# A change to a kernel

A Trainium2 kernel in raw Bass. Each change is traced through the code before it is run; then its result is given, and at the end why.

## The inputs

From the reference program:

~~~python
D_MODEL = 1024
BATCH = 1
SEQ = 256
DEPTH = 1
DEC_BATCH = 8
DEC_SEQ = 1
PAST_LEN = 2048
PAGE_SIZE = 128
HG_HEADS = 8
HG_KEY = 128
HG_VAL = D_MODEL // HG_HEADS
HG_KW = HG_HEADS * HG_KEY
HG_VW = HG_HEADS * HG_VAL
HG_CHUNK = 32
POOL_WINDOWS = (2, 4, 8, 16)
POOL_GROUPS = 4
POOL_W = D_MODEL
POOL_GW = POOL_W // POOL_GROUPS
POOL_BUF = 15
N_EXPERTS = 32
TOP_K = 4
D_FF = D_MODEL
SWIGLU_LIMIT = 7.0
SWIGLU_ALPHA = 1.702
MOE_BLOCK = 128
PLE_DIM = 256
EPS = 1e-6
IN_COLS = 2 * HG_KW + 2 * HG_VW + POOL_W + 2 * D_MODEL
kernel_name = "hgrn2_pool_gated_moe_ple_step"
_drawn_inputs = setup_inputs
def setup_inputs(seed: int = 0) -> dict:
    key = jax.random.key(seed)
    ks = iter(jax.random.split(key, 32))
    def nrm(shape, scale):
        return scale * jax.random.normal(next(ks), shape, jnp.float32)
    def gain(shape):
        return 1.0 + nrm(shape, 0.05)
    return {
        "x_prompt": nrm((BATCH, SEQ, D_MODEL), 1.0),
        "x_sample": nrm((DEC_BATCH, DEC_SEQ, D_MODEL), 1.0),
        "p_prompt": nrm((DEPTH, BATCH, SEQ, PLE_DIM), 1.0),
        "p_sample": nrm((DEPTH, DEC_BATCH, DEC_SEQ, PLE_DIM), 1.0),
        "state_hgrn": nrm((DEPTH, DEC_BATCH, HG_HEADS, HG_KEY, HG_VAL), 0.5),
        "state_pool": nrm((DEPTH, DEC_BATCH, POOL_BUF, POOL_W), 1.0),
        "g_mix": gain((DEPTH, D_MODEL)),
        "w_in": nrm((DEPTH, D_MODEL, IN_COLS), D_MODEL ** -0.5),
        "hg_lb_logits": nrm((DEPTH + 1, HG_KW), 0.1),
        "hg_norm": gain((DEPTH, HG_VAL)),
        "w_pool": nrm((DEPTH, POOL_GROUPS, POOL_GW, POOL_GW), POOL_GW ** -0.5),
        "pool_scale": gain((DEPTH, POOL_W)),
        "w_out": nrm((DEPTH, D_MODEL, D_MODEL), D_MODEL ** -0.5),
        "g_ffn": gain((DEPTH, D_MODEL)),
        "w_router": nrm((DEPTH, D_MODEL, N_EXPERTS), D_MODEL ** -0.5),
        "b_router": nrm((DEPTH, N_EXPERTS), 0.01),
        "w_gate": nrm((DEPTH, N_EXPERTS, D_MODEL, D_FF), D_MODEL ** -0.5),
        "b_gate": nrm((DEPTH, N_EXPERTS, D_FF), 0.01),
        "w_up": nrm((DEPTH, N_EXPERTS, D_MODEL, D_FF), D_MODEL ** -0.5),
        "b_up": nrm((DEPTH, N_EXPERTS, D_FF), 0.01),
        "w_down": nrm((DEPTH, N_EXPERTS, D_FF, D_MODEL), D_FF ** -0.5),
        "b_down": nrm((DEPTH, N_EXPERTS, D_MODEL), 0.01),
        "g_ple": gain((DEPTH, D_MODEL)),
        "w_ple_gate": nrm((DEPTH, D_MODEL, D_MODEL), D_MODEL ** -0.5),
        "w_ple_proj": nrm((DEPTH, PLE_DIM, D_MODEL), PLE_DIM ** -0.5),
        "g_final": gain((D_MODEL,)),
    }
def setup_inputs(seed=0):
    import zlib
    import numpy as np
    out = dict(_drawn_inputs(seed))
    spreads = {}
    factors = {'b_gate': 8.0, 'b_up': 8.0, 'b_down': 8.0, 'g_ple': 7.31}
    for name, (base, spread) in spreads.items():
        noise = np.random.default_rng([zlib.crc32(name.encode()), seed]).standard_normal(out[name].shape)
        drawn = base * np.exp(spread * noise) if base else spread * noise
        out[name] = __import__('jax').numpy.asarray(drawn.astype(out[name].dtype))
    for name, factor in factors.items():
        out[name] = (out[name] * factor).astype(out[name].dtype)
    return out
~~~

## The kernel

This version passes the check below. Parts that the changes do not touch are left out, as marked.

~~~python
from contextlib import ExitStack
import numpy as np
import concourse.bass as bass
from concourse import mybir
F32 = mybir.dt.float32
I32 = mybir.dt.int32
U32 = mybir.dt.uint32
ALU = mybir.AluOpType
ACT = mybir.ActivationFunctionType
AX_X = mybir.AxisListType.X
P = 128
D = 1024
SEQ = 256
NS = 8
T = SEQ + NS
TS = (P, P, NS)
NT = len(TS)
ORD = (2, 0, 1)
FRONT = (0, 2, 1)
KD = D // P
H = 8
CH = 32
# ... lines 23 to 25 left out
NE = 32
TOPK = 4
CAP = 64
NBLK = -(-T // CAP)
NTAB = NBLK * NE + 2
# ... lines 31 to 33 left out
FAR = 4096.0
# ... lines 35 to 38 left out
RING = 16
# ... lines 40 to 93 left out
def build(nc, x_prompt, x_sample, p_prompt, p_sample, state_hgrn, state_pool, g_mix, w_in,
# ... lines 95 to 100 left out
    drain_count, before = {}, {}
    seen, last = {"a": 0, "v": 0}, {}
    for name, bank, e in jobs:
        seen[e] += 1
        drain_count[name] = seen[e]
        before[name] = last.get(bank)
        last[bank] = name
    with ExitStack() as ctx:
        def sem(name):
            return ctx.enter_context(nc.semaphore(name))
        arena = ctx.enter_context(nc.sbuf_tensor("arena", [P, 53208], F32))
        bank = [ctx.enter_context(nc.psum_tensor(f"bank{n}", [P, HALF], F32)) for n in range(8)]
# ... lines 113 to 117 left out
        def view(start, floats, rows=P):
            return arena[0:rows, start:start + floats]
        R = take(NGRAN * GRAN)
        X = take(3 * D)
        HT = take(KD * T)
# ... lines 123 to 132 left out
        before_t = view(take(P), P)
        ones = view(take(P), P)
# ... lines 135 to 137 left out
        wr = view(take(KD * NE), KD * NE).rearrange("p (k e) -> p k e", k=KD)
# ... lines 139 to 145 left out
        br_b = view(take(NE), NE)
# ... lines 147 to 155 left out
        ks = view(take(64), 64).rearrange("p (h b) -> p h b", h=H)
# ... lines 157 to 164 left out
        hT = heads(HT)
# ... lines 166 to 199 left out
        bias_gu = view(V, HALF)
        bias_dd = view(V + HALF, HALF)
        xT_e = view(G12, D)
        y_sb = sig_sb = act_sb = view(G12 + D, D)
        g_sb = actT = view(TMP, D)
        u_sb = view(G0, D)
        comb = view(DM, T)
        slot_tab = view(HT, 3 * NTAB).rearrange("p (t c) -> p t c", t=3)
        wt_tab = view(HT + 3 * NTAB, 3 * NTAB).rearrange("p (t c) -> p t c", t=3)
        ohw = view(HT + 6 * NTAB, 3 * P).rearrange("p (t c) -> p t c", t=3)
        oh = view(HT + 6 * NTAB + 3 * P, 3 * P).rearrange("p (t c) -> p t c", t=3)
        esel = view(HT + 6 * NTAB + 6 * P, P)
        eis = view(HT + 6 * NTAB + 7 * P, NTAB)
        iota = view(take(P), P)
        def small(n, k=1):
            start = G12 + D + small.at
            small.at += 3 * n
            return view(start, 3 * n).rearrange("p (t c) -> p t c", t=3)
        small.at = 0
        lg, msk, wdn = (small(NE) for _ in range(3))
        hit = small(TOPK * NE).rearrange("p t (k e) -> p t k e", k=TOPK)
# ... lines 221 to 224 left out
        assert small.at <= D
        ptok = view(BAND + T, 3 * PLE).rearrange("p (t d) -> p t d", t=3)
        pT = [view(MASKS, T), view(BAND, T)]
        pps = [view(OG + t * D, D) for t in range(NT)]
# ... lines 229 to 241 left out
        s_x = [sem(f"x_tile{t}_loaded") for t in range(NT)]
# ... lines 243 to 268 left out
        s_rt = sem("router_vector_step")
        s_rta = sem("router_exponentials")
        s_oh = sem("token_selectors_ready")
# ... lines 272 to 290 left out
        s_xg = sem("gathered_rows_in_psum")
# ... lines 292 to 297 left out
        s_ys = sem("expert_output_in_sbuf")
        s_mix = sem("combined_slice_in_psum")
        s_mixed = sem("combined_slice_added_to_turned_x")
        s_esel = sem("expert_selector_ready")
# ... lines 302 to 307 stand in the diff
        s_stst = sem("prompt_state_stored")
        s_dloop = sem("vector_step_in_expert")
        s_sq3 = sem("squares_before_gate_summed")
# ... lines 311 to 324 left out
        def wait_drained(eng, name):
            eng.wait_ge(drained[drainer[name]], drain_count[name])
# ... lines 327 to 330 left out
        def lanes(t):
            return slice(0, TS[t])
        def toks(t):
            return slice(t * P, t * P + TS[t])
# ... lines 335 to 342 left out
        def halves(h):
            return slice(h * HALF, (h + 1) * HALF)
        def pieces(t):
            return range(2 if t < 2 else 4)
        def cols(t, n):
            return halves(n) if t < 2 else slice(n * 256, (n + 1) * 256)
# ... lines 349 to 351 left out
        def gate_cols(t, n):
            return slice(256 + 256 * n, 512 + 256 * n) if t == 1 and n > 0 else cols(t, n)
# ... lines 354 to 359 left out
        def turned_bank(name, dst, copy):
            _, t, half = name
            n = TS[t]
# ... lines 363 to 369 stand in the diff
        first_loads = [sum(place_of(a) == g for a in range(2 * NGRAN * PER) if a not in early) for g in range(RING)]
        last_loads = [sum(a % RING == g for a in range(2 * NGRAN, 2 * NGRAN * PER)) for g in range(RING)]
        block = ctx.enter_context(nc.Block())
        @block.sync
        def _(sp):
# ... lines 375 to 377 left out
            for c, (_, col) in enumerate(W_CHUNKS):
                if c >= NSLOT:
                    wait_filled(sp, last_use[c - NSLOT])
                for n in range(4 if c == 0 else 0):
                    ks_ = slice(2 * n, 2 * n + 2)
# ... lines 383 to 396 left out
            def load_twins(i, e, count):
                for at_ in range(count):
# ... lines 399 to 405 left out
            def load_ple(blocks):
                used = NGRAN * NE * blocks + 3
# ... lines 408 to 452 left out
            for j in range(2):
                for one in range(2):
                    at_ = 2 * NGRAN * PER - 2 + one
                    sp.wait_ge(s_used, 2 * NGRAN * (PAIRS - PER) + at_ + 3)
                    done = s_gr[at_ % RING] if j else s_half[one]
                    sp.dma_start(gran[at_ % RING][:, j, :], source(at_, NE - 2 * PER)[:, j, :]).then_inc(done, 16)
# ... lines 459 to 468 left out
        def _(pool):
            chain = [0]
            def step(ins):
                chain[0] += 1
                ins.then_inc(s_pool, 1)
                pool.wait_ge(s_pool, chain[0])
# ... lines 475 to 540 left out
            for r in range(4):
                rows = slice(r * NE, (r + 1) * NE)
                pool.dma_start(bias_gu[rows], (b_gate, b_up)[r // 2][0][:, halves(r % 2)]).then_inc(ld["bias"], 16)
                pool.dma_start(bias_dd[rows], b_down[0][:, halves(r % 2)]).then_inc(ld["bdown"], 16)
# ... lines 545 to 547 left out
            for r in range(4):
                rows = slice(r * NE, (r + 1) * NE)
                step(pool.tensor_copy(esel[rows].rearrange("p (e c) -> p e c", e=2),
                                      ident[rows, r * NE:r * NE + 2].unsqueeze(2).to_broadcast([NE, 2, CAP])))
            for r in range(4):
                rows = slice(r * NE, (r + 1) * NE)
                step(pool.tensor_copy(eis[rows, 0:NBLK * NE].rearrange("p (b e) -> p b e", e=NE),
                                      ident[rows, rows].unsqueeze(1).to_broadcast([NE, NBLK, NE])))
            pool.memset(eis[:, NBLK * NE:NTAB], 0.0).then_inc(s_esel, 1)
# ... lines 557 to 559 left out
            def finish(r1):
                for n, t in enumerate((0, 2, 1)):
# ... lines 562 to 564 left out
                    pool.tensor_tensor(s, s, power[lanes(t)], ALU.pow).then_inc(s_r3, 1)
                for t, first, n, parts_ in ((0, 12, 1, 2), (2, 14, 3, 1), (1, 16, 4, 3)):
# ... lines 567 to 574 left out
                    pool.tensor_tensor(s, s, power[lanes(t)], ALU.pow).then_inc(s_fin, 1)
# ... lines 576 to 580 left out
        def _(pe):
            def begin(name):
                if before[name]:
                    wait_drained(pe, before[name])
# ... lines 585 to 601 left out
            def keep_warm(n, out, width=256):
                for _ in range(n):
                    pe.matmul(out[:, 0:width], ident, x[:, 0, 0:width], start=True, stop=True)
            def wait_turned(tag, tiles=range(NT)):
# ... lines 606 to 740 left out
            for t in range(2):
                for half in range(2):
# ... lines 743 to 751 left out
                    for j in range(4):
                        h = 4 * half + j
                        for c in range(4):
                            n = 4 * t + c
                            if n > 0:
                                ins = pe.matmul(job_bank(name)[CH * c:CH * c + CH, j * P:(j + 1) * P],
                                                qh[:, h, n * CH:(n + 1) * CH], state[n][:, h, :], start=False, stop=True,
                                                skip_group_check=True, tile_position=(0, CH * c))
# ... lines 760 to 788 left out
            for c in range(KD):
                name, g = ("ypT", c), c // 2
                begin(name)
# ... lines 792 to 802 left out
            def product(tag, t, src, w, slices=KD):
                if t < 2:
                    for half in range(2):
                        name = (tag, t, half)
                        begin(name)
# ... lines 808 to 813 left out
                else:
                    begin((tag, 2, 0))
# ... lines 816 to 822 left out
            product("x1", 2, mT, wout)
            product("x1", 0, mT, wout)
            def merge_product(half, ks):
                name = ("x1", 1, half)
                for k in ks:
                    if k == 0:
                        begin(name)
# ... lines 830 to 833 left out
            def turn_x(t, half, n_used=0):
                for n in pieces(t)[2 * half:2 * half + 2] if t == 2 else (half,):
                    wait_drained(pe, ("x1", t, n))
                name, n = ("xq", t, half), TS[t]
                begin(name)
                for j, k in enumerate(range(4 * half, 4 * half + 4) if t < 2 else range(KD)):
                    if t == 2 and k == 4:
                        wait_drained(pe, ("x1", 2, 3))
# ... lines 842 to 846 left out
            def logits(out, t, ks):
                for k in ks:
                    for c in (0, 32, 64, 96)[:1 if t < 2 else 4]:
                        ins = pe.matmul(out[c:c + TS[t], t * NE:(t + 1) * NE], hT[:, k, toks(t)], wr[:, k, :],
                                        start=(k == 0), stop=(k == KD - 1), skip_group_check=True)
# ... lines 852 to 858 left out
            begin(("lg", 0))
            wait_drained(pe, ("xq", 2, 0))
            logits(bank[0], 2, range(KD))
# ... lines 862 to 897 stand in the diff
                for t in range(NT):
                    for r in range(4):
                        ins = pe.matmul(bank[5][r * NE:(r + 1) * NE, toks(t)], wdn[lanes(t), t, :],
                                        ident[lanes(t), lanes(t)], start=True, stop=True, tile_position=(0, r * NE))
                fill_done(ins, ("wT",))
            def down_bias(k):
                rows = slice(k // 4 * NE, (k // 4 + 1) * NE)
                pe.matmul(bank[4 + k % 4][:, 0:T], bias_dd[rows, k % 4:HALF:4], wT[rows, :], start=True,
                          stop=False, skip_group_check=True, tile_position=(rows.start, 0))
            def turn_x1(k):
                for t in range(NT):
                    pe.matmul(bank[4 + k % 4][:, toks(t)], x[lanes(t), t, k * P:(k + 1) * P], ident[lanes(t), lanes(t)],
                              start=(t == 0), stop=False, skip_group_check=True)
            def turn_embeddings():
                pe.wait_ge(ld["ptok"], 32)
                for k in range(2):
                    begin(("pT", k))
                    for t in range(NT):
# ... lines 916 to 922 stand in the diff
                for k in ks:
                    for t in range(2):
                        ins = pe.matmul(bank[banks[k // 2]][:, (k % 2) * P:(k % 2 + 1) * P], x[:, t, k * P:(k + 1) * P], oh[:, t, :],
                                        start=(k % 2 == 0 and t == 0), stop=False, skip_group_check=True)
                        if signal and k == 0 and t == 0:
                            ins.then_inc(signal, n_used)
            def gather_samples(halves_, banks):
                for j in range(2):
                    for r in [r for half in halves_ for r in (2 * half, 2 * half + 1)]:
                        rows = slice(32 * r, 32 * r + NS)
                        ins = pe.matmul(bank[banks[r]][:, j * P:(j + 1) * P], x[rows, 2, j * P:(j + 1) * P], oh[rows, 2, :],
                                        start=False, stop=True, skip_group_check=True, tile_position=(32 * r, 0))
                        if j == 1 and r % 2 == 1:
                            ins.then_inc(s_xg, 1)
# ... lines 937 to 941 left out
            def project(t, n):
                name = ("pp", t, n)
                begin(name)
# ... lines 945 to 950 left out
            def pair(i0, n, opening=False, late=False, biased=False, last=False, project_tiles=False, alone=False, twins=False,
# ... lines 952 to 973 left out
                            pe.wait_ge(s_gr[at_ % RING], (i0 - PAIRS) * (16 * 2 * NGRAN // RING) + 16 * (once + at_ // RING + 1))
                            yield gran[at_ % RING]
                def products(m, out, src, first, steps=range(4)):
# ... lines 977 to 985 stand in the diff
                            turn_weights()
                        if late and m == 1 and g == 3:
                            pe.wait_ge(s_mixed, 8 * (i + 1))
# ... lines 989 to 992 left out
                            project(2, 0)
                        if project_tiles and m == 1:
                            for half in ((), (0,), (1, 2), (3,))[g]:
# ... lines 996 to 1002 stand in the diff
                                for j in range(2):
                                    k = 2 * g + j
                                    for one in range(2):
                                        ins = pe.matmul(out[c][hp(one), :],
                                                        src[:, k * P + CAP * one:k * P + CAP * one + CAP],
# ... lines 1008 to 1020 left out
                        for j in range(2):
# ... lines 1022 to 1024 left out
                            for c in range(2):
                                if halved and j == 1 and c == 1:
                                    ins.then_inc(s_yh, 1)
                                for one in range(2):
                                    ins = pe.matmul(out[c][hp(one), :],
                                                    src[:, k * P + CAP * one:k * P + CAP * one + CAP],
                                                    w[one][:, j, halves(c)], start=(first and k == 0),
# ... lines 1032 to 1037 left out
                def biases(n_esel):
                    pe.wait_ge(s_esel, n_esel)
                    for r in range(4):
                        rows = slice(r * NE, (r + 1) * NE)
                        pe.matmul((GATE + UP)[r][:, :], esel[rows], bias_gu[rows], start=(r >= 2), stop=False,
                                  skip_group_check=(r < 2), tile_position=(r * NE, 0))
                def turn_combination(out):
                    pe.wait_ge(s_ohw, i + 1)
                    for t in range(NT):
                        ins = pe.transpose(out[:, toks(t)], ohw[lanes(t), t, :], ident[lanes(t), lanes(t)])
# ... lines 1048 to 1050 left out
                def next_gate_steps():
                    for g in range(3):
# ... lines 1053 to 1055 left out
                        for j in range(2):
                            k = 2 * g + j
                            for c in range(2):
                                for one in range(2):
                                    ins = pe.matmul(GATE[c][hp(one), :],
                                                    xT_e[:, k * P + CAP * one:k * P + CAP * one + CAP],
# ... lines 1062 to 1064 left out
                if opening:
                    for name in (("lg", 0), ("lg", 1), ("xq", 0, 0), ("x1", 1, 0), ("xq", 2, 0)):
# ... lines 1067 to 1069 left out
                    products(0, GATE, xT_e, True, range(3))
                    biases(i + 1)
                elif alone:
                    pe.wait_ge(s_xe, 2 * i + 1)
                    pe.wait_ge(s_mixed, 8 * (i + 1))
                    products(0, GATE, xT_e, True, range(3))
                    biases(i + 1)
                products(0, GATE, xT_e, False, range(3, 4)).then_inc(s_gate, 1)
                products(1, UP, xT_e, False).then_inc(s_up, 1)
                if not last:
# ... lines 1080 to 1083 left out
                    pe.wait_ge(s_oh, i + 2)
# ... lines 1085 to 1091 left out
                for c in range(2):
                    pe.wait_ge(s_actr, 2 * i + c + 1)
                    turn_half(AT, act_sb, c).then_inc(s_aT, 1)
# ... lines 1095 to 1100 left out
                def mix(ks, banks):
                    for k in ks:
# ... lines 1103 to 1107 left out
                        pe.matmul(out, y_sb[:, k * P:(k + 1) * P], comb, start=not (late or biased), stop=True,
                                  skip_group_check=True).then_inc(s_mix, 1)
# ... lines 1110 to 1116 left out
                else:
# ... lines 1118 to 1123 left out
                    if opening:
                        for name in (("wT",), ("rank",)):
# ... lines 1126 to 1134 left out
            def finish(r):
                blocks = NBLK if r else 1
                def turn_back(t):
                    pe.wait_ge(s_mixed, 8 * (blocks * PAIRS + 1))
                    for half in range(2):
                        name = ("xr" + r, t, half)
                        begin(name)
                        for j in range(4):
                            ins = pe.transpose(job_bank(name)[lanes(t), j * P:(j + 1) * P], xt[:, 4 * half + j, toks(t)], ident)
                        fill_done(ins, name)
                def gate(t, half):
                    name = ("pg" + r, t, half)
                    begin(name)
# ... lines 1148 to 1153 left out
                def first_gate(ks):
                    for k in ks:
# ... lines 1156 to 1160 left out
                        for half in range(2):
                            name = ("pg" + r, 0, half)
                            if k == 0:
                                begin(name)
# ... lines 1165 to 1173 left out
                turn_back(1)
                first_gate(range(6, KD))
                gate(2, 0)
                gate(1, 0)
# ... lines 1178 to 1188 stand in the diff
                for n in range(PER):
                    pair(PER * q, n, twins=True, next_twins=True)
            pair(LATE, 0, biased=True, twins=True, next_twins=True)
            pair(LATE, 1, late=True, twins=True, next_twins=True)
# ... lines 1193 to 1200 left out
            with pe.If(more > 0):
                pe.wait_ge(s_out, 64)
                pe.wait_ge(s_oh, PAIRS + 1)
                gather(range(KD), STEADY)
                gather_samples(range(2), STEADY)
# ... lines 1206 to 1212 left out
        def _(act):
# ... lines 1214 to 1216 left out
            def turned(tag, dst, tiles=range(NT)):
                for t in tiles:
# ... lines 1219 to 1223 left out
            def rms(s, n, done, lane=0):
                act.wait_ge(s_act, chain[0])
                act.activation(s, s, ACT.Sqrt, bias=eps[lane:lane + s.shape[0]], scale=1.0 / n).then_inc(done, 1)
# ... lines 1227 to 1229 left out
            def squares(scratch, count, tiles=range(NT)):
                for t in tiles:
                    if count == 0:
                        act.wait_ge(s_x[t], 16)
                    else:
                        wait_drained(act, ("x1", t, pieces(t)[-1]))
                    s = stat[lanes(t), 4 * count + t:4 * count + t + 1]
                    sum_squares(x[lanes(t), t, :], scratch(t)[lanes(t)], s)
# ... lines 1238 to 1362 left out
            ins.then_inc(s_xs, 1)
            squares(lambda t: xT_e, 1, (1,))
            act.activation(stat[:, 31:32], eps, ACT.Exp)
            act.wait_ge(s_rt, 3)
            act.activation(exw, exw, ACT.Exp).then_inc(s_rta, 1)
            def rows_in(i, c):
                act.wait_ge(s_xg, 2 * i + c + 1)
# ... lines 1370 to 1377 left out
            def times_gain(pairs, done):
                act.wait_ge(ld["gple"], 16)
                act.wait_ge(s_mixed, 8 * (pairs + 1))
                for k in range(KD):
                    act.activation(xT[:, k, :], xt[:, k, :], ACT.Copy, scale=gple[:, k:k + 1]).then_inc(done, 1)
# ... lines 1383 to 1410 left out
            def finish(r):
                first = 3 if r else 0
                def sum_x(t):
                    wait_drained(act, ("xr" + r, t, 1))
                    if t != ORD[1]:
                        act.wait_ge(s_sq3, first + (0, 2, 1)[t])
                    act.activation(sq[lanes(t)], xo[lanes(t), t, :], ACT.Square, scale=1.0 / 32,
                                   accum_out=stat[lanes(t), 8 + t:9 + t]).then_inc(s_sq3, 1)
                def gated(t, n):
# ... lines 1420 to 1422 left out
                    drain_done(act.activation(pgs[lanes(t), t, gate_cols(t, n)], gate_piece(r, t, n), ACT.Sigmoid,
                                              scale=stat[c:c + TS[t], 8 + t:9 + t]), name)
                def sum_final(t, n, c):
# ... lines 1426 to 1428 left out
                    if (t, n) == (0, 0):
                        act.wait_ge(s_sq3, first + 3)
                    else:
                        act.wait_ge(s_sqf, nth)
                    act.activation(sq[lanes(t), w], xo[lanes(t), t, w], ACT.Square, scale=1.0 / 32,
                                   accum_out=stat[lanes(t), c:c + 1]).then_inc(s_sqf, 1)
# ... lines 1435 to 1476 left out
        def _(dve):
            chain = [0]
            def step(ins):
                chain[0] += 1
                ins.then_inc(s_dve, 1)
                dve.wait_ge(s_dve, chain[0])
# ... lines 1483 to 1494 left out
            dve.tensor_reduce(stat[0:NS, 2:3], htok[0:NS, 2, :], AX_X, ALU.add).then_inc(s_sqs, 1)
            for n, t in enumerate(FRONT):
# ... lines 1497 to 1499 left out
                dve.tensor_scalar(htok[lanes(t), t, :], x[lanes(t), t, :], s, None, ALU.mult).then_inc(s_rows, 1)
# ... lines 1501 to 1609 left out
            for t in range(2):
                for half in range(2):
                    for c in range(4):
# ... lines 1613 to 1619 left out
                        for j in range(4):
                            h = 4 * half + j
                            ins = dve.scalar_tensor_tensor(state[n + 1][:, h, :], state[n][:, h, :],
                                                           ebl[:, h, n:n + 1], job_bank(name)[:, j * P:(j + 1) * P],
                                                           ALU.mult, ALU.add)
# ... lines 1625 to 1638 left out
            for g, w in enumerate(WINDOWS):
                two, src, shift = slice(2 * g, 2 * g + 2), uT[:, 2 * g:2 * g + 2], 1
                for n in range(g + 1):
                    lo = 2 * shift - 1
                    step(dve.tensor_tensor(sums[n % 2][:, :, lo:272], src[:, :, lo:272], src[:, :, lo - shift:272 - shift],
                                           ALU.add))
# ... lines 1645 to 1654 left out
            for g, w in enumerate(WINDOWS):
                two = slice(2 * g, 2 * g + 2)
                ins = dve.scalar_tensor_tensor(dT[:, two, SEQ:T], uT[:, two, 16 + SEQ:16 + T], 1.0 / w - 1.0,
                                               bank[3][:, 2 * g * NS:(2 * g + 2) * NS].rearrange("p (k b) -> p k b", k=2),
                                               ALU.mult, ALU.add)
# ... lines 1660 to 1662 left out
            for t in range(2):
                for half in range(2):
                    name, four = ("oT", t, half), slice(4 * half, 4 * half + 4)
# ... lines 1666 to 1669 left out
            for c in range(KD):
# ... lines 1671 to 1676 left out
                dve.tensor_tensor(mT[:, c, :], mT[:, c, :], gbT[:, c, :], ALU.add).then_inc(s_merged, 1)
            def add_to_x(tag, t, parts_=None):
                for n in parts_ or pieces(t):
                    name = (tag, t, n)
                    wait_filled(dve, name)
                    xs = half_by_fours(x[lanes(t), t, halves(n if t < 2 else n // 2)])
                    if t == 2:
                        xs = xs[:, 64 * (n % 2):64 * (n % 2) + 64, :]
                    drain_done(dve.tensor_tensor(xs, half_every_fourth(piece(name)), xs, ALU.add), name)
            def root(t):
                dve.wait_ge(s_sumsq, 3 + ORD.index(t) + 1)
                return dve.reciprocal(rinv[lanes(t), t:t + 1], stat[lanes(t), 4 + t:5 + t])
            rms, rinv = stat[:, 4:7], stat[:, 24:27]
            for t in (2, 0):
                add_to_x("x1", t)
# ... lines 1692 to 1694 left out
            def by_expert(rows):
                return rows.rearrange("p t (e c) -> p t e c", e=2)
            slots = iota[:, CAP:2 * CAP].unsqueeze(1).unsqueeze(1).to_broadcast([P, NT, 2, CAP])
            def select_tokens(i):
                mine = slot_tab[:, :, bass.ds(2 * i, 2)].unsqueeze(3).to_broadcast([P, NT, 2, CAP])
# ... lines 1700 to 1711 stand in the diff
                dve.tensor_tensor(by_expert(ohw), by_expert(oh), weight, ALU.mult).then_inc(s_ohw, 1)
            def select_experts(i):
                mine = eis[:, bass.ds(2 * i, 2)].unsqueeze(2).to_broadcast([P, 2, CAP])
                dve.tensor_copy(esel.rearrange("p (e c) -> p e c", e=2), mine).then_inc(s_esel, 1)
            def turned_x1(t, half):
                name, n = ("xq", t, half), TS[t]
                ks_ = slice(4 * half, 4 * half + 4) if t < 2 else slice(0, KD)
# ... lines 1719 to 1722 left out
            experts = iota[:, 0:NE].unsqueeze(1).to_broadcast([P, TOPK, NE])
            def choose(tiles):
                for t in tiles:
                    ins = dve.max(top[:, t, :], lg[:, t, :])
                step(ins)
                for t in tiles:
                    ins = dve.max_index(topi[:, t, :], top[:, t, :], lg[:, t, :])
                step(ins)
                for t in tiles:
                    ins = dve.tensor_copy(topf[:, t, :], topi[:, t, :])
                step(ins)
                for t in tiles:
                    ins = dve.tensor_tensor(hit[:, t], experts, topf[:, t, 0:TOPK].unsqueeze(2).to_broadcast(
                        [P, TOPK, NE]), ALU.is_equal)
                step(ins)
                for t in tiles:
                    ins = dve.tensor_reduce(msk[:, t, :], hit[:, t].rearrange("p k e -> p e k"), AX_X, ALU.add)
                ins.then_inc(s_rt, 1)
            def logits(c, t):
                rows = slice(c, c + TS[t])
                return dve.scalar_tensor_tensor(lg[rows, t, :], job_bank(("lg", t % 2))[rows, t * NE:(t + 1) * NE],
                                                rinv[rows, t:t + 1], br_b[rows], ALU.mult, ALU.add)
# ... lines 1745 to 1749 left out
            add_to_x("x1", 1, (0,))
            dve.wait_ge(ld["br"], 16)
            wait_filled(dve, ("lg", 0))
            for c in (0, 32, 64, 96):
                logits(c, 2)
            drain_done(logits(0, 0), ("lg", 0))
            wait_drained(dve, ("lg", 0))
# ... lines 1757 to 1763 stand in the diff
            drain_done(logits(0, 1), ("lg", 1))
            wait_drained(dve, ("lg", 1))
            choose((1,))
            dve.tensor_tensor(exw, top[:, :, 0:TOPK], top[:, :, 0:1].to_broadcast([P, NT, TOPK]), ALU.subtract)\
               .then_inc(s_rt, 1)
            one_hot = [P, NT, TOPK, NE]
# ... lines 1770 to 1781 stand in the diff
            step(dve.tensor_tensor(exw, exw, rsum.to_broadcast([P, NT, TOPK]), ALU.mult))
            step(dve.tensor_tensor(hit, hit, exw.unsqueeze(3).to_broadcast(one_hot), ALU.mult))
            dve.tensor_reduce(wdn, hit.rearrange("p t k e -> p t e k"), AX_X, ALU.add).then_inc(s_rt, 1)
            def first_rows_in(c):
                dve.wait_ge(s_xg, c + 1)
                for n in range(2):
                    ks_ = slice(4 * c + 2 * n, 4 * c + 2 * n + 2)
                    ins = dve.tensor_tensor(xT_e[:, ks_.start * P:ks_.stop * P].rearrange("p (k c) -> p k c", k=2),
                                            bank[OPENING[2 * c + n]][:, 0:2 * P].rearrange("p (k c) -> p k c", k=2),
# ... lines 1791 to 1796 stand in the diff
            drain_done(dve.tensor_scalar(flag, stat[0:1, 16:17], CAP + 0.5, None, ALU.is_gt), ("rank",))
            dve.memset(wt_tab[:, :, NBLK * NE:NTAB], 0.0)
            dve.wait_ge(s_rt, 4)
            step(dve.tensor_tensor(wt_tab[:, :, 0:NBLK * NE].rearrange("p t (b e) -> p t b e", e=NE),
# ... lines 1801 to 1808 stand in the diff
                if not last:
                    select_tokens(i + 1)
                dve.wait_ge(s_gate, i + 1)
                for c in range(2):
# ... lines 1813 to 1816 left out
                if first:
# ... lines 1818 to 1822 left out
                def activate(c):
                    dve.wait_ge(s_uclip, 2 * i + c + 1)
                    dve.scalar_tensor_tensor(by_fours(act_sb)[:, c], every_fourth(u_sb)[:, c], 1.0, every_fourth(g_sb)[:, c],
                                             ALU.add, ALU.mult).then_inc(s_actr, 1)
# ... lines 1827 to 1848 left out
                if last:
                    for k in range(KD):
# ... lines 1851 to 1853 left out
                        dve.scalar_tensor_tensor(xT[:, k, :], src, gple[:, k:k + 1], xT[:, k, :], ALU.mult, ALU.add)\
                           .then_inc(s_xTk, 1)
                        dve.tensor_tensor(xt[:, k, :], src, xt[:, k, :], ALU.add).then_inc(s_mixed, 1)
                    finish("")
                else:
                    for k in range(KD):
                        src = bank[4 + k % 4][:, 0:T]
                        dve.wait_ge(s_mix, 8 * i + k + 1)
                        if first:
                            ins = dve.tensor_copy(xt[:, k, :], src)
                        else:
                            ins = dve.tensor_tensor(xt[:, k, :], src, xt[:, k, :], ALU.add)
                        ins.then_inc(s_mixed, 1)
                    dve.wait_ge(s_mixed, 8 * (i + 2))
            def finish(r):
                r1 = 1 if r else 0
                def rows_of_x(t):
                    for half in range(2):
                        name = ("xr" + r, t, half)
                        wait_filled(dve, name)
                        drain_done(dve.tensor_copy(half_every_fourth(xo[lanes(t), t, halves(half)]),
                                                   half_by_fours(job_bank(name)[lanes(t), :])), name)
                def final(t, w, n):
                    wait_drained(dve, ("pg" + r, t, n))
                    o = pgs[lanes(t), t, w]
                    step(dve.tensor_tensor(o, pps[t][lanes(t), w], o, ALU.mult))
                    dve.tensor_tensor(xo[lanes(t), t, w], xo[lanes(t), t, w], o, ALU.add).then_inc(s_xfin, 1)
                def scale(t, w, c):
                    dve.wait_ge(s_fin, 3 * r1 + (1, 3, 2)[t])
                    b = stat[lanes(t), c:c + 1]
# ... lines 1884 to 1935 left out
~~~

## The check

Each version is built for the chip and then run in the instruction-level simulator with its race detector on. The run must end, and the outputs must be finite and agree with the reference within bounds. A version can fail by a data race, a semaphore race, a deadlock, NaN or inf, wrong values, a read of memory that it has not written, or a refusal by the build. The simulator fills memory that was never written with NaN and refuses most reads of bytes that still belong to an earlier tile.

## Change 1, to the kernel above

~~~diff
--- before.py
+++ after.py
@@ -302,6 +302,8 @@
         s_xs = sem("sample_rows_in_four_row_groups")
         s_regrouped = sem("rows_of_x_regrouped_by_fours")
         s_sel = sem("tokens_of_experts_found")
+        s_rank2 = sem("ranks_of_first_tile_and_samples_in_psum")
+        s_oh2 = sem("first_selectors_of_first_tile_and_samples_ready")
         s_rinv = sem("rms_of_last_tile_ready")
         s_early = {n: sem(f"early_piece{n}_loaded") for n in early}
         s_end = sem("experts_done")
@@ -363,7 +365,7 @@
             ks_ = slice(4 * half, 4 * half + 4) if t < 2 else slice(0, KD)
             src = job_bank(name)[:, 0:(ks_.stop - ks_.start) * n].rearrange("p (k t) -> p k t", t=n)
             copy(name, dst[:, ks_, toks(t)], src)
-        OPENING, STEADY = (6, 7, 2, 3), (0, 1, 6, 7)
+        OPENING, STEADY = (2, 3, 6, 7), (0, 1, 6, 7)
         FIRST = RING + len(early)
         def place_of(at_):
             return (at_ + 5 - sum(n < at_ for n in early)) % RING if at_ < FIRST else at_ % RING
@@ -862,36 +864,50 @@
             wait_drained(pe, ("xq", 0, 1))
             fill_done(logits(bank[0], 0, range(KD)), ("lg", 0))
             merge_product(1, range(KD))
+            def rank(t, lhs, rows, s, start, stop):
+                return pe.matmul(bank[4][rows, t * NE:(t + 1) * NE], lhs, msk[lanes(s), s, :], start=start, stop=stop,
+                                 skip_group_check=True)
+            def count(s, start, stop):
+                return pe.matmul(bank[4][0:8, 3 * NE:4 * NE], ones[lanes(s), 0:8], msk[lanes(s), s, :], start=start,
+                                 stop=stop, skip_group_check=True)
             turn_x(1, 0, 6)
-            keep_warm(1, bank[5], P)
+            begin(("rank",))
+            pe.wait_ge(s_rt, 1)
+            rank(0, before_t, slice(0, P), 0, True, True)
+            rank(2, ones, slice(0, P), 0, False, False)
+            for c in (0, 32, 64, 96):
+                ins = rank(2, before_t[0:NS, 0:NS], slice(c, c + NS), 2, False, True)
+            ins.then_inc(s_rank2, 1)
             turn_x(1, 1)
             begin(("lg", 1))
             wait_drained(pe, ("xq", 1, 0))
             logits(bank[1], 1, range(4))
             wait_drained(pe, ("xq", 1, 1))
             fill_done(logits(bank[1], 1, range(4, KD)), ("lg", 1))
-            keep_warm(1, bank[5])
-            begin(("rank",))
-            pe.wait_ge(s_rt, 1)
-            def rank(t, lhs, rows, s, start, stop):
-                return pe.matmul(bank[4][rows, t * NE:(t + 1) * NE], lhs, msk[lanes(s), s, :], start=start, stop=stop,
-                                 skip_group_check=True)
-            def count(s, start, stop):
-                return pe.matmul(bank[4][0:8, 3 * NE:4 * NE], ones[lanes(s), 0:8], msk[lanes(s), s, :], start=start,
-                                 stop=stop, skip_group_check=True)
-            rank(0, before_t, slice(0, P), 0, True, True)
+            GATE, UP, AT = bank[0:2], bank[2:4], bank[4:6]
+            def first_gather(t, ks):
+                for k in ks:
+                    ins = pe.matmul(bank[OPENING[k // 2]][:, (k % 2) * P:(k % 2 + 1) * P], x[:, t, k * P:(k + 1) * P],
+                                    oh[:, t, :], start=(k % 2 == 0 and t == 0), stop=(t == 1), skip_group_check=True)
+                return ins
+            pe.wait_ge(s_oh2, 1)
+            pe.wait_ge(s_xs, 1)
+            for name in (("xq", 0, 0), ("x1", 1, 0)):
+                wait_drained(pe, name)
+            first_gather(0, range(KD))
+            for j in range(2):
+                for r in range(4):
+                    rows = slice(32 * r, 32 * r + NS)
+                    pe.matmul(bank[OPENING[r]][:, j * P:(j + 1) * P], x[rows, 2, j * P:(j + 1) * P], oh[rows, 2, :],
+                              start=False, stop=False, skip_group_check=True, tile_position=(32 * r, 0))
             rank(1, ones, slice(0, P), 0, False, False)
-            rank(2, ones, slice(0, P), 0, False, False)
-            for c in (0, 32, 64, 96):
-                rank(2, before_t[0:NS, 0:NS], slice(c, c + NS), 2, False, False)
+            rank(1, ones[0:NS, :], slice(0, P), 2, False, False)
             count(0, False, False)
             count(2, False, False)
-            keep_warm(1, bank[5])
             pe.wait_ge(s_rt, 2)
             rank(1, before_t, slice(0, P), 1, False, True)
-            rank(2, ones, slice(0, P), 1, False, True)
             fill_done(count(1, False, True), ("rank",))
-            keep_warm(2, bank[5])
+            keep_warm(1, bank[5])
             def turn_weights():
                 pe.wait_ge(s_rt, 4)
                 begin(("wT",))
@@ -916,7 +932,6 @@
                         ins = pe.transpose(job_bank(("pT", k))[:, toks(t)], ptok[lanes(t), t, k * P:(k + 1) * P],
                                            ident[lanes(t), lanes(t)])
                     fill_done(ins, ("pT", k))
-            GATE, UP, AT = bank[0:2], bank[2:4], bank[4:6]
             def hp(one):
                 return slice(CAP * one, CAP * one + CAP)
             def gather(ks, banks, signal=None, n_used=1):
@@ -977,9 +992,6 @@
                     for g in steps:
                         if m == 2 and g % 2 == 0:
                             pe.wait_ge(s_aTs, 2 * i + g // 2 + 1)
-                        if opening and m == 0 and g == 1:
-                            gather(range(4, KD), OPENING)
-                            gather_samples((1,), OPENING)
                         if m == 0 and g == 2:
                             pe.wait_ge(s_xe, 2 * i + 2)
                         if opening and m == 1 and g == 0:
@@ -996,7 +1008,7 @@
                                 project(half // 2, half % 2)
                         if last and m == 1 and g >= 2:
                             pe.wait_ge(s_mixed, 8 * (i + 1))
-                            keep_warm(2, bank[6])
+                            keep_warm(1, bank[6])
                         if last and (m, g) == (1, 3):
                             w = list(granules(m, g))
                             for c in range(2):
@@ -1178,11 +1190,8 @@
                 gate(1, 1)
                 gate(1, 2)
             pe.wait_ge(s_oh, 1)
-            pe.wait_ge(s_xs, 1)
-            for t in range(2):
-                wait_drained(pe, ("xq", 1, t))
-            gather(range(4), OPENING)
-            gather_samples((0,), OPENING)
+            for c in range(2):
+                first_gather(1, range(4 * c, 4 * c + 4)).then_inc(s_xg, 1)
             pair(0, 0, opening=True)
             pair(0, 1, next_twins=True)
             with pe.Fori(1, LATE // PER) as q:
@@ -1700,12 +1709,12 @@
                 dve.tensor_tensor(by_expert(oh), slots, mine, ALU.is_equal).then_inc(s_sel, 1)
                 dve.wait_ge(s_sel, i)
                 dve.tensor_tensor(oh, oh, rinv.unsqueeze(2).to_broadcast([P, NT, P]), ALU.mult).then_inc(s_oh, 1)
-            def select_first():
-                for t in range(NT):
+            def select_first(tiles, done):
+                for t in tiles:
                     for e in range(2):
                         ins = dve.tensor_scalar(oh[:, t, CAP * e:CAP * e + CAP], iota[:, CAP:2 * CAP],
                                                 slot_tab[:, t, e:e + 1], rinv[:, t:t + 1], ALU.is_equal, ALU.mult)
-                ins.then_inc(s_oh, 1)
+                ins.then_inc(done, 1)
             def weigh_tokens(i):
                 weight = wt_tab[:, :, bass.ds(2 * i, 2)].unsqueeze(3).to_broadcast([P, NT, 2, CAP])
                 dve.wait_ge(s_oh, i + 1)
@@ -1757,7 +1766,14 @@
             choose((2, 0))
             add_to_x("x1", 1, (1,))
             turned_x1(1, 0)
+            def slots_of(b, tiles=slice(0, NT)):
+                return dve.scalar_tensor_tensor(slot_tab[:, tiles, b * NE:(b + 1) * NE],
+                                                bank[4][:, 0:NT * NE].rearrange("p (t e) -> p t e", t=NT)[:, tiles],
+                                                FAR - CAP * b, msk[:, tiles], ALU.add, ALU.mult)
             turned_x1(1, 1)
+            dve.wait_ge(s_rank2, 1)
+            step(slots_of(0, slice(0, NT, 2)))
+            select_first((0, 2), s_oh2)
             root(1).then_inc(s_rinv, 1)
             wait_filled(dve, ("lg", 1))
             dve.wait_ge(s_rinv, 1)
@@ -1770,12 +1786,8 @@
             dve.wait_ge(s_rt, 2)
             dve.memset(slot_tab[:, :, NBLK * NE:NTAB], 0.0)
             wait_filled(dve, ("rank",))
-            def slots_of(b):
-                return dve.scalar_tensor_tensor(slot_tab[:, :, b * NE:(b + 1) * NE],
-                                                bank[4][:, 0:NT * NE].rearrange("p (t e) -> p t e", t=NT),
-                                                FAR - CAP * b, msk, ALU.add, ALU.mult)
-            step(slots_of(0))
-            select_first()
+            step(slots_of(0, slice(1, 2)))
+            select_first((1,), s_oh)
             dve.wait_ge(s_rta, 1)
             step(dve.tensor_reduce(ssum, exw, AX_X, ALU.add))
             step(dve.reciprocal(rsum, ssum))
@@ -1791,6 +1803,7 @@
                                             gffn_4[:, ks_].unsqueeze(2).to_broadcast([P, 2, P]), ALU.mult)
                 ins.then_inc(s_xe, 1)
             first_rows_in(0)
+            first_rows_in(1)
             for b in range(1, NBLK):
                 slots_of(b)
             step(dve.tensor_reduce(stat[0:8, 16:17], bank[4][0:8, 3 * NE:4 * NE], AX_X, ALU.max))
@@ -1801,8 +1814,6 @@
                                    wdn.unsqueeze(2).to_broadcast([P, NT, NBLK, NE]),
                                    rms.unsqueeze(2).unsqueeze(3).to_broadcast([P, NT, NBLK, NE]), ALU.mult))
             def pair(i, first=False, last=False):
-                if first:
-                    first_rows_in(1)
                 dve.wait_ge(s_xg, 2 * i + 2)
                 weigh_tokens(i)
                 dve.wait_ge(s_ohw, i + 1)
~~~

### Trace

1. The hunks in order.
 - New semaphores `s_rank2` and `s_oh2`.
 - `OPENING` becomes (2, 3, 6, 7).
 - PE: the bank 4 ranks of tile 0 and the samples move between `turn_x(1, 0, 6)` and `turn_x(1, 1)`. A first gather of tile 0 and the samples into banks 2, 3, 6, 7 follows the tile 1 logits. The tile 1 ranks follow that, and some `keep_warm` calls go.
 - `GATE, UP, AT` are defined earlier.
 - The late gather inside `products` goes, and one `keep_warm` shrinks.
 - Before `pair(0, 0)`, tile 1 is gathered with two `s_xg` increments.
 - DVE: `select_first` takes tiles and a semaphore. `slots_of` takes tiles, and both run for tiles (0, 2) before `root(1)`.
 - Tile 1 is handled after the rank fill, and `first_rows_in(1)` moves ahead of the pairs.

2. Rank arithmetic. The old order of tokens was tile 0, tile 1, samples. The new one is tile 0, samples, tile 1:
 - tile 1 gets `ones` over tile 0, `ones[0:NS, :]` over the 8 samples and `before_t` over itself;
 - the samples get `ones` over tile 0 and their own `before_t[0:NS, 0:NS]`.
 Every token still has a distinct slot per expert, and the count sums tiles 0, 2 and 1. Slot order alone does not alter the result.

3. Written bits in bank 4. `rank(0, before_t, ..., True, True)` clears the bank and sets columns 0:32. Columns 64:96 have clear bits, so `rank(2, ones, ..., 0, False, False)` overwrites 128 rows, and four 8-row matmuls then add. Columns 32:64 and 96:128 are still clear when `rank(1, ones, ...)` and `count(0, ...)` reach them, so those overwrite. Some rows of 64:96 last saw `stop=False`. By the Trainium skill's PSUM page `last_mm` has no observable effect, so the sums stand.

4. Does DVE reading bank 4 collide with PE writing it? The early `slots_of(0, slice(0, NT, 2))` follows `dve.wait_ge(s_rank2, 1)`. PE's next bank 4 write, `rank(1, ones, ...)`, comes after `pe.wait_ge(s_oh2, 1)`. That increment belongs to `select_first`, issued after `step(slots_of(...))` has completed. The two engines alternate in bank 4.

5. Can the new waits form a cycle? PE's `pe.wait_ge(s_rt, 1)` needs `choose((2, 0))`. That precedes DVE's `add_to_x("x1", 1, (1,))` and needs only `lg` 0. DVE's `turned_x1(1, 1)` needs PE's `turn_x(1, 1)`, which comes after the early rank. PE can reach it once `begin(("rank",))` passes. The job table is left out. The old gather waited for `("xq", 1, t)` before writing banks 6 and 7, which suggests those jobs sit there and not in bank 4. No cycle appears in the printed lines.

6. Banks of the first gather. PE has waited for both `("xq", 1, ...)` drains before the second half of the logits, and now waits for `("xq", 0, 0)` and `("x1", 1, 0)`; `("xq", 2, 0)` was awaited before the sample logits. Per bank, the first matmul (even k, t = 0) has `start=True`, while odd k has `start=False` on clear bits. Samples add to k = 2r + j, and tile 1 adds last. `s_xg` rises once per four slices, to 2, as `first_rows_in(0)` and `first_rows_in(1)` expect. The sums are complete before they are read.

7. Which bytes do the moved DVE writes touch? `slot_tab` and `oh` are views inside `HT`, and `hT = heads(HT)` is the stationary operand of the router logits.
 - `NBLK` = ceil(264/64) = 5, so `NTAB` = 5·32 + 2 = 162.
 - `oh` starts at HT + 972 + 384 = HT + 1356. Tile 0 is 1356..1484, tile 1 is 1484..1612 and tile 2 is 1612..1740.
 - `HT` has 8·264 = 2112 floats. With slice k at k·264, k = 5 is 1320..1584 and its tile 1 tokens (128..256) are 1448..1576. For k = 6 the slice starts at 1584 and its tile 1 tokens are 1712..1840.

8. The early slot table comes first. Tile 0 writes HT + 0..32, which is k = 0 tokens 0..32. Tile 2 writes HT + 324..356, which is k = 1 tokens 60..92. Both ranges hold tile 0 tokens, whose logits finished before `wait_filled(dve, ("lg", 0))`. That write is harmless.

9. The early selectors are next. `select_first((0, 2), s_oh2)` writes `oh` tile 0, of which 1448..1484 are tokens 128..164 of k = 5. It also writes tile 2, of which 1712..1740 are tokens 128..156 of k = 6. PE reads exactly these floats in `logits(bank[1], 1, range(4, KD))`, through `hT[:, k, toks(t)]` with t = 1.

10. Does any line order the two? PE starts those logits after `wait_drained(pe, ("xq", 1, 1))`, given by DVE's `turned_x1(1, 1)`. DVE then goes on with `dve.wait_ge(s_rank2, 1)`, raised by PE before `turn_x(1, 1)` and so before any `lg` 1 matmul. The `step` afterwards is DVE's own. The next line is `select_first`. The wait that covers the reads, `wait_filled(dve, ("lg", 1))`, comes after it. In the old code both `slots_of(0)` and `select_first()` stood behind that wait. PE's own `s_oh2` wait holds back only PE instructions issued after the logits, not the DVE write.

11. Could the unseen body of `heads` avoid the overlap? A token-major layout would put tile 1 at floats 1024..2048, which contains all of `oh`. Under either packing of the 2112 floats the ranges meet. The diff does not move `oh`.

12. The engines are independent and synchronise only through semaphores, as the Trainium skill's architecture overview states. So this is a write after read with no order: DVE may replace `hT` while PE multiplies by it. Tile 1's logits could also turn wrong, but the race detector should meet the unordered accesses first. `first_rows_in` and the smaller `keep_warm` add no earlier fault. The forecast is a data race on the arena, between `oh` and `hT`.

Verdict before the run: it fails with a data race (chance of passing: 4 in 100).

### Result

The version failed with a data race.

~~~text
RaceCondition: Single-core race (core 0)
WRITE(arena) without proper synchronization with prior op READ(arena) which is PE instruction #923, but this WRITE is only synchronized with PE instructions through #917.
Prior Instruction I-2165 :  PE Matmult out=[dt.float32@bank1_set+32:[[512, 128], [1, 32]]] in=[dt.float32@arena_set+52416:[[53208, 128], [1, 32]], dt.float32@arena_set+29096:[[53208, 128], [1, 128]]] start_tensor_calc=False stop_tensor_calc=False tile_size=(128, 128) tile_position=(0, 0) 
Current Instruction I-6510 : DVE TensorScalarPtr out=[dt.float32@arena_set+29068:[[53208, 128], [1, 64]]] in=[dt.float32@arena_set+53107:[[53208, 128], [1, 64]], dt.float32@arena_set+27649:[[53208, 128], [1, 1]], dt.float32@arena_set+52769:[[53208, 128], [1, 1]]] op0=AluOpType.is_equal reverse0=False op1=AluOpType.mult reverse1=False apply_transpose=False is_tensor_scalar_addr=False is_scalar_tensor_tensor=False is_tensor_tensor_scan=False negate_second_output=False 
~~~

## Trying a fix

Steps 9 and 10 found it. Arena 29068 is the second half of `oh` tile 0; the read at 29096 is `hT` slice 5 in `logits(bank[1], 1, range(4, KD))`. `select_first((0, 2), s_oh2)` must follow `wait_filled(dve, ("lg", 1))`, still ahead of tile 1's choice.

~~~diff
--- before.py
+++ after.py
@@ -1774,7 +1774,7 @@
             dve.wait_ge(s_rank2, 1)
             step(slots_of(0, slice(0, NT, 2)))
-            select_first((0, 2), s_oh2)
             root(1).then_inc(s_rinv, 1)
             wait_filled(dve, ("lg", 1))
+            select_first((0, 2), s_oh2)
             dve.wait_ge(s_rinv, 1)
             drain_done(logits(0, 1), ("lg", 1))
~~~

The fill of `("lg", 1)` follows every read of tile 1's tokens in `hT`, so both early `oh` tiles are covered. PE signals it before waiting for `s_oh2`, so no cycle arises, and bank 4 still alternates. The early gather can still run during tile 1's choice. The remaining risk is an ordering that `first_rows_in(1)` used to supply: `s_xe` now reaches 2 before the tables are written, and some consumers of that order are left out. Chance of passing: 77 in 100.

The patched version passed the check.

The run passed. DVE's early selectors now wait for the tile 1 logits that read `hT`; the patched version was not run on a chip. The patch cures the fault. It gives up building the first selectors of tile 0 and the samples beside those logits, and keeps the early slots and the split gather. That the moved call waits for the reads rests on `fill_done` and `wait_filled`, whose bodies are left out; the passing run agrees with it. In the forecast, "before the tables are written" is too wide: the first block of `slot_tab` is written earlier.

## Why change 1 failed

The rule comes from the Trainium skill's architecture overview: engines synchronise only through semaphores, so when one engine overwrites bytes that another still reads, semaphore waits must order the write after the old tenant's last read of those bytes. Before the change, `select_first()` stood behind `wait_filled(dve, ("lg", 1))`, and that wait ordered its writes after the reads. A chip has the same unordered overwrite and could compute wrong logits (not run).

The trace in hindsight. The forecast was right, and by the real cause. Steps 7, 9 and 10 decided it, and they hold. Steps 4 and 5 rested on the left-out job table: that `rank(1, ones, ...)` is PE's next bank 4 write, and that `("xq", 1, t)` lies outside bank 4. The message confirms the slice-major layout that step 11 left open, since the k = 5 read lands at HT + 1448. The patched version keeps the early `slots_of`, which agrees with step 8, and moves only the selectors, so it supports steps 2 to 6 in the simulator. The overlap in k = 6, 1712..1740, is not named by the message; the moved line covers it too. Step 1 counts one `keep_warm` that shrinks, but two do: the last one on `bank[5]` and the one on `bank[6]` both go from 2 to 1. The fault does not turn on this.

To carry over. When a write into an aliased view moves ahead of a wait, work out the offsets it covers in the old tenant and check each remaining read or write of them, slice by slice, against the waits still in front.
